# A change to a kernel

A Trainium2 kernel in raw Bass. Each change is traced through the code before it is run; then its result is given, and at the end why.

## The inputs

From the reference program:

~~~python
D_MODEL = 2048
BATCH = 1
SEQ = 256
DEPTH = 1
GDN_HEAD_DIM = 128
GDN_HEADS = D_MODEL // GDN_HEAD_DIM
GDN_WIDTH = GDN_HEADS * GDN_HEAD_DIM
CONV_K = 4
CHUNK = 64
SWA_HEAD_DIM = 64
SWA_Q_HEADS = D_MODEL // SWA_HEAD_DIM
SWA_KV_HEADS = SWA_Q_HEADS // 8
SWA_Q_WIDTH = SWA_Q_HEADS * SWA_HEAD_DIM
SWA_KV_WIDTH = SWA_KV_HEADS * SWA_HEAD_DIM
WINDOW = 128
N_BRANCH = 2
D_FF = 4 * D_MODEL
PROJ_SIZES = (3 * GDN_WIDTH, GDN_WIDTH, GDN_HEADS, GDN_HEADS, SWA_Q_WIDTH, SWA_KV_WIDTH, SWA_KV_WIDTH, N_BRANCH * D_MODEL)
D_IN = 3 * GDN_WIDTH + GDN_WIDTH + 2 * GDN_HEADS + SWA_Q_WIDTH + 2 * SWA_KV_WIDTH + N_BRANCH * D_MODEL
NORM_EPS = 1e-6
kernel_name = "hybrid_gdn_swa_gated_parallel_trunk"
_drawn_inputs = setup_inputs
def setup_inputs(seed: int = 0) -> dict:
    key = jax.random.key(seed)
    ks = jax.random.split(key, 16)
    f32 = jnp.float32
    nrm = lambda k, shape, scale: jax.random.normal(k, shape, f32) * scale
    dt = jnp.exp(jax.random.uniform(ks[5], (DEPTH, GDN_HEADS), f32, np.log(1e-3), np.log(1e-1)))
    return {
        "x": jax.random.normal(ks[0], (BATCH, SEQ, D_MODEL), f32),
        "norm1_g": 1.0 + nrm(ks[1], (DEPTH, D_MODEL), 0.02),
        "w_in": nrm(ks[2], (DEPTH, D_MODEL, D_IN), D_MODEL ** -0.5),
        "conv_w": nrm(ks[3], (DEPTH, CONV_K, 3 * GDN_WIDTH), CONV_K ** -0.5),
        "a_log": jnp.log(jax.random.uniform(ks[4], (DEPTH, GDN_HEADS), f32, 1.0, 16.0)),
        "dt_bias": dt + jnp.log(-jnp.expm1(-dt)),
        "gdn_norm_g": 1.0 + nrm(ks[6], (DEPTH, GDN_HEAD_DIM), 0.02),
        "attn_sinks": nrm(ks[7], (DEPTH, SWA_Q_HEADS), 0.5),
        "w_branch_gdn": nrm(ks[8], (DEPTH, GDN_WIDTH, D_MODEL), GDN_WIDTH ** -0.5),
        "w_branch_swa": nrm(ks[9], (DEPTH, SWA_Q_WIDTH, D_MODEL), SWA_Q_WIDTH ** -0.5),
        "w_out": nrm(ks[10], (DEPTH, D_MODEL, D_MODEL), D_MODEL ** -0.5),
        "norm2_g": 1.0 + nrm(ks[11], (DEPTH, D_MODEL), 0.02),
        "w_ff_up": nrm(ks[12], (DEPTH, D_MODEL, D_FF), D_MODEL ** -0.5),
        "w_ff_down": nrm(ks[13], (DEPTH, D_FF, D_MODEL), D_FF ** -0.5),
        "final_norm_g": 1.0 + nrm(ks[14], (D_MODEL,), 0.02),
    }
def setup_inputs(seed=0):
    import zlib
    import numpy as np
    out = dict(_drawn_inputs(seed))
    spreads = {}
    factors = {'norm1_g': 4.347,
     'gdn_norm_g': 8.0,
     'attn_sinks': 142.203,
     'norm2_g': 12.745,
     'final_norm_g': 21.416}
    for name, (base, spread) in spreads.items():
        noise = np.random.default_rng([zlib.crc32(name.encode()), seed]).standard_normal(out[name].shape)
        drawn = base * np.exp(spread * noise) if base else spread * noise
        out[name] = jnp.asarray(drawn.astype(out[name].dtype))
    for name, factor in factors.items():
        out[name] = (out[name] * factor).astype(out[name].dtype)
    return out
~~~

## The kernel

This version passes the check below. Parts that the changes do not touch are left out, as marked.

~~~python
from contextlib import ExitStack
import concourse.bass as bass
from concourse import mybir
import numpy as np
ALU = mybir.AluOpType
ACT = mybir.ActivationFunctionType
F32 = mybir.dt.float32
F32R = mybir.dt.float32r
U32 = mybir.dt.uint32
AX_X = mybir.AxisListType.X
P = 128
T = 256
NT = T // P
D = 2048
KT = D // P
DFF = 4 * D
NB = 512
HG = 4
NG = 4
C = 64
NCH = T // C
U = NT * HG
HQ = 8
CK = 2
CPO = KT // CK
RING = 4
# ... lines 27 to 33 left out
OUT_WO = OUT_MIX2 + 8
OUT_FF = OUT_WO + 4
FF_UP, FF_DOWN = 8, 4
CH_FF = OUT_FF * CPO
CH_HALF = FF_UP * CPO + FF_DOWN * 2 * CPO
N_CHUNKS = CH_FF + 2 * CH_HALF
G, BETA, BHALF, K_OUT, K_DEC, DCOL, Q_OUT, CHDEC0, CHDEC1 = range(9)
# ... lines 41 to 55 stand in the diff
DVE_CW, DVE_PAR = -23, 0
DVE_TAPS = {ITEM_K: (-5, 0, 4), ITEM_Q: (8, 8, 11)}
# ... lines 58 to 70 stand in the diff
Q = 32
UP_T, UP_HI, UP_LO = range(0, 8), 10, 13
PAIR_T, PAIR_HI, PAIR_LO = range(0, 8), (10, 12), (12, 14)
BIAS, EXPS, PNORM = (2, 5, 18, 21), (4, 7, 20, 23), (8, 11, 24, 27)
OS_HI, OS_LO = (8, 24), (9, 25)
def hybrid_trunk(nc, x, weights, w_ba, colp_d, rowp_d, masks_d, dist_d, fgain_d, out):
    with ExitStack() as ctx:
        def sb(name, shape, dt=F32, where=ctx):
            return where.enter_context(nc.sbuf_tensor(name, shape, dt))
        def sem(name):
            return ctx.enter_context(nc.semaphore(name))
# ... lines 82 to 97 left out
        with ExitStack() as mixers:
            og_hi = sb("og_hi", [P, KT, T], F32R, mixers)
            og_lo = sb("og_lo", [P, KT, T], F32R, mixers)
            with ExitStack() as gdn:
                rawg = sb("rawg", [P, 4, NT, NB], where=gdn)
                cT = sb("cT", [P, HG, T], where=gdn)
                vb = sb("vb", [P, NT, NB], where=gdn)
# ... lines 105 to 110 left out
                S = sb("S", [P, HG, P], where=gdn)
# ... lines 112 to 114 left out
                rg = sb("rg", [P, 5, 8], where=gdn)
# ... lines 116 to 135 left out
        J = ctx.enter_context(nc.psum_tensor("J", [P, 4, NB], F32))
        ident, tri, chunk_ones, ones = (masks[:, i * P:(i + 1) * P] for i in range(4))
        (tri64, eye64, upi, up, nlow1, nup1, *levels) = (
            masks[:, 4 * P + i * C:4 * P + (i + 1) * C] for i in range(16))
# ... lines 140 to 145 stand in the diff
        chunk_sel = colp[:, 225:227]
        dt_bias, a_log = rowp[:, 0:32], rowp[:, 32:64]
        slopes, sinks = rowp[:, 64:96], rowp[:, 96:128]
        def row_scale(k, t):
            return stat[:, 16 + 2 * k + t:17 + 2 * k + t]
        Q_SCALE, GATE_SCALE = 3, 4
# ... lines 152 to 158 left out
        kU, qU = (kqf[:, i * HG * T:(i + 1) * HG * T] for i in range(2))
        vU = qn[:].rearrange("p t n -> p (t n)")
# ... lines 161 to 171 left out
        qn3, kn3, vb3 = (a[:].rearrange("p t (h e) -> p (t h) e", h=HG) for a in (qn, kn, vb))
# ... lines 173 to 177 left out
        ba = vb[:].rearrange("p t n -> p (t n)")
        baT = kn[0:64, 0, 0:T]
        kdup = rawg[:, 0]
        def by_quarter(a):
            return a.rearrange("p (q m i) -> p m q i", q=P // Q, m=HG)
        def by_head(a):
# ... lines 184 to 196 stand in the diff
            return a.rearrange("p (a b) c -> p b a c", b=2)
        level_out = J[:, 0:2, 0:U * C // 2].rearrange("p b (a c) -> p b a c", c=C)
        def scu(kind):
            return scg[:, kind * U:(kind + 1) * U]
# ... lines 201 to 211 left out
        ident_in, colp_in = sem("ident_in"), sem("colp_in")
        params_in, x_in, x_back, raw_in = sem("params_in"), [sem(f"x_in{i}") for i in range(5)], [sem(f"x_back{i}") for i in range(4)], [sem(f"raw_in{i}") for i in range(RING)]
        hi_ready, lo_ready, chunk_used = sem("hi_ready"), sem("lo_ready"), sem("chunk_used")
        ssq_x, sum_link, sum_ready, half_ready, r_x = (
            sem(n) for n in ("ssq_x", "sum_link", "sum_ready", "half_ready", "r_x"))
        turn_T, turn_hi, turn_lo = sem("turn_T"), sem("turn_hi"), sem("turn_lo")
        wba_ready, ba_done, baT_ready, ba_T, ba_link, ba_act = (
            sem(n) for n in ("wba_ready", "ba_done", "baT_ready", "ba_T", "ba_link", "ba_act"))
# ... lines 220 to 225 stand in the diff
            sem(n) for n in ("vb_done", "nsq_done", "nssq_done", "nr_link", "nr_done", "norm_done"))
        inv_link, beta_done, beta_rows = sem("inv_link"), sem("beta_done"), sem("beta_rows")
        nq_done = sem("nq_done")
        rows_rhs, rows_done, arg_done, exp_done, mask_done = (
            sem(n) for n in ("rows_rhs", "rows_done", "arg_done", "exp_done", "mask_done"))
        kk_done, kqp_done, kqm_done, at_ready, x0_link, xu_link, u0_ready, bt_ready, vpass, w_ready, zpass, inv_done, solve_set = (
            sem(n) for n in ("kk_done", "kqp_done", "kqm_done", "at_ready", "x0_link", "xu_link", "u0_ready", "bt_ready", "vpass", "w_ready", "zpass", "inv_done", "solve_set"))
# ... lines 233 to 240 stand in the diff
            sem(n) for n in ("score_done", "bias_done", "pick_link", "max_link", "negm_done", "exps_done"))
        p_T, pT_copied, own_cut, prev_cut, pv_done, l_link, prob_done = (sem(n) for n in ("p_T", "pT_copied", "own_cut", "prev_cut", "pv_done", "l_link", "prob_done"))
        os_hi_done, os_lo_done = sem("os_hi_done"), sem("os_lo_done")
        gate_done, merged, merge_link = sem("gate_done"), sem("merged"), sem("merge_link")
        relu_done, relu_sq, up_T, act_hi_done, act_lo_done = (
            sem(n) for n in ("relu_done", "relu_sq", "up_T", "act_hi_done", "act_lo_done"))
        x_added, y_dve, y_act, y_out = sem("x_added"), sem("y_dve"), sem("y_act"), sem("y_out")
        half_used, half_added, nat_ready, nat_link = (sem(n) for n in ("half_used", "half_added", "nat_ready", "nat_link"))
        block = ctx.enter_context(nc.Block())
        @block.sync
        def _(sp):
            for i in range(4):
                sp.dma_start(raw[:, i], weights[i]).then_inc(raw_in[i], 16)
                for n in ((0, 1) if i == 0 else (i + 1,)):
                    cols = X_COLS[n]
                    sp.dma_start(xres[:, :, cols], x[:, :, cols]).then_inc(x_in[n], 16)
            def front_write(k):
                w, n = divmod(k, 3)
                sp.wait_ge(rawg_a, 4 * w + n + 1)
                sp.wait_ge(rawg_d, 4 * w + n + 1)
                if k > 1:
                    sp.wait_ge(front_T, k - 1)
# ... lines 263 to 275 stand in the diff
                                front_write(3 * w + n)
                            if c == 4 * CPO * w + SP_BACK[n]:
                                front_read(3 * w + n)
                    sp.wait_ge(lo_ready, c - RING + 1)
                    sp.dma_start(raw[:, c % RING], weights[c]).then_inc(raw_in[c % RING], 16)
            def stream(a, b):
                with sp.Fori(a, b) as q:
                    for i in range(RING):
                        sp.wait_ge(lo_ready, RING * q + (i - RING + 1))
# ... lines 285 to 296 stand in the diff
                for n, i in enumerate((0, 1, 3)):
                    sp.wait_ge(y_dve, 3 * t + n + 1)
                    sp.dma_start(out[:, t, i * NB:(i + 1) * NB], nat[:, t, i * NB:(i + 1) * NB]).then_inc(y_out, 16)
            sp.wait_ge(y_out, 16 * 4 * NT)
        @block.tensor
        def _(pe):
            mm, tr = nc.tensor.matmul, nc.tensor.transpose
# ... lines 304 to 317 left out
            def output(c0, par, aT_hi, aT_lo, free, jobs=None, nch=CPO, h0=0, before=None, end=None, fine=None):
                for c in range(nch if end is None else end):
                    if before:
                        before(c)
                    pe.wait_ge(lo_ready, c0 + (c + 1))
                    if c == 0:
                        for s_free, v in free:
                            if not isinstance(v, int) or v > 0:
                                pe.wait_ge(s_free, v)
                    for k in range(CK):
                        for t in range(NT):
                            last = product(par, t, aT_hi, aT_lo, c, k, c == 0 and k == 0, c == nch - 1 and k == CK - 1)
                            if k == CK - 1 and t == NT - 1:
                                last.then_inc(chunk_used, 1)
                            if fine:
                                fine(NT * (h0 + c * CK + k) + t)
                        if jobs:
                            jobs(h0 + c * CK + k)
# ... lines 336 to 346 left out
            def turn_units(b0, src, done):
                for u in range(U):
                    ins = tr(J[:, b0 + u // HG, (u % HG) * P:(u % HG + 1) * P], src[:, u * P:(u + 1) * P], ident)
                ins.then_inc(done, 1)
            def k_step(s, g):
                if s == PE_BACK[ITEM_K]:
                    pe.wait_ge(silu_done, 4 * g + 1)
# ... lines 354 to 356 left out
            def spread(even, odd, lhs, rhs, done):
                for a in range(U // 2):
                    for b, bank in enumerate((even, odd)):
                        for ck in range(2):
                            r, to = rows(ck), rows(ck ^ b)
                            ins = mm(J[to, bank, a * C:(a + 1) * C], lhs[r, 2 * a + b], rhs[r, 2 * a + b],
                                     start=True, stop=True)
                ins.then_inc(done, 1)
            def square(done):
# ... lines 366 to 370 left out
                ins.then_inc(done, 1)
            def inner(bank, other, done):
                for u in range(U):
                    c, m = divmod(u, 2)
                    for par in range(2):
                        kc = head(kU, c, 2 * m + par)
                        oc = head(qU, c, 2 * m + par) if other else kc
                        ins = mm(J[rows(par), bank, u * C:(u + 1) * C], kc, oc, start=True, stop=True)
                ins.then_inc(done, 1)
            def gdn_step(s, g):
# ... lines 381 to 387 stand in the diff
                    pe.wait_ge(rows_rhs, 2 * g + 2)
                    mm(J[:, 1], chunk_ones, mat(M_B0), start=True, stop=True)
                    inner(0, False, kk_done)
# ... lines 391 to 399 stand in the diff
                for lv in range(LEVELS):
                    if s == PE_INV_V[lv]:
# ... lines 402 to 410 left out
                if s == PE_QT:
                    pe.wait_ge(inv_done, LEVELS * (g + 1))
                    pe.wait_ge(vb_done, g + 1)
                    pe.wait_ge(kqm_done, g + 1)
                    spread(3, 2, mat(M_X), mat(M_KQ), qt_done)
                for c in range(NCH):
                    if s == PE_P1[c]:
                        pe.wait_ge(s_ready, (NCH - 1) * g + c)
                        pe.wait_ge(silu_done, 4 * g + 2)
                        if c > 1:
                            pe.wait_ge(o_done, NCH * g + (NCH + c))
# ... lines 422 to 427 left out
                    if s == PE_P2[c]:
# ... lines 429 to 431 left out
                        else:
                            pe.wait_ge(rh_done, (NCH - 1) * g + c)
# ... lines 434 to 440 left out
                    if s == PE_P3[c]:
                        pe.wait_ge(vo_done, NCH * g + (c + 1))
                        if c == 0:
                            pe.wait_ge(norm_done, g + 1)
                        for m in range(2):
                            for par in range(2):
# ... lines 447 to 458 stand in the diff
                for m in range(HG):
                    for t in range(NT):
                        ins = tr(J[:, m, (2 + t) * P:(3 + t) * P],
                                 xres[:, t, j * NB + m * P:j * NB + (m + 1) * P], ident)
# ... lines 463 to 616 left out
        def _(act):
# ... lines 618 to 626 left out
            def output(q0, jobs, epilogue, nch=CPO, h0=0, turned=None):
                for c in range(nch):
                    split(q0, c + AHEAD)
                    if turned is not None and c + 2 < CPO:
                        turn(turned, c + 2)
                    for k in range(CK):
                        if jobs:
                            jobs(h0 + c * CK + k)
                epilogue()
            def turn(k, i):
                dst = og_hi if k == 1 else hT_hi
                act.wait_ge(turn_T, 8 * k + i + 1)
                if k == 1:
                    A(dst[:, 2 * i:2 * i + 2, :], J[:, i % 4].rearrange("p (a t) -> p a t", a=2), ACT.Copy,
                      scale=0.5).then_inc(turn_hi, 1)
                    return
                for kk in range(2):
                    ins = A(dst[:, 2 * i + kk, :], J[:, i % 4, kk * T:(kk + 1) * T], ACT.Copy,
                            scale=gain_cols[k][:, 2 * i + kk:2 * i + kk + 1])
# ... lines 646 to 664 left out
                return job
            def conv(n, g, dst):
                act.wait_ge(front_T, 3 * g + (n + 1))
# ... lines 668 to 678 stand in the diff
                    act.wait_ge(cw_ready, g + 1)
# ... lines 680 to 688 stand in the diff
                    act.wait_ge(arg_done, g + 1)
                    A(mat(M_X), mat(M_X), ACT.Exp)
                    A(mat(M_U), mat(M_U), ACT.Exp, scale=-1.0).then_inc(exp_done, 1)
                if h == ACT_CONV[ITEM_Q]:
                    conv(ITEM_Q, g, qnT)
                if h == ACT_NORM:
                    act.wait_ge(par_ready, g + 1)
                    act.wait_ge(nsq_done, 2 * g + 1)
                    for u in range(U):
                        ins = A(kn3[:, u], J[:, u // HG, (u % HG) * P:(u % HG + 1) * P], ACT.Copy, scale=scu(K_DEC)[:, u:u + 1])
                    ins.then_inc(norm_done, 1)
                if h == ACT_TANH[ITEM_Q]:
# ... lines 701 to 707 stand in the diff
                    act.wait_ge(conv_tap, 9 * g + 9)
                    A(vbT, cT[:], ACT.Tanh, scale=0.5).then_inc(tanh_done, 1)
                if h == ACT_SOLVE:
                    act.wait_ge(inv_done, LEVELS * g + (LEVELS - 1))
                    A(solve[:, 0::2, 0], uq[:, 0::2], ACT.Copy)
                    for r, at in halves():
                        ins = A(solve[r, 1::2, 0], uq[at, 1::2], ACT.Copy)
                    ins.then_inc(solve_set, 1)
                if h == ACT_Z:
                    act.wait_ge(silu_done, 4 * g + 3)
# ... lines 718 to 720 left out
                    A(zs2, z_raw, ACT.Tanh, scale=0.5).then_inc(tanh_done, 1)
# ... lines 722 to 728 left out
                for c in range(NCH):
                    if h == ACT_VO[c]:
                        act.wait_ge(p2_done, NCH * g + (c + 1))
                        A(VO[:, 0:2 * P], J[:, 1, 0:2 * P], ACT.Copy).then_inc(vo_done, 1)
                        if c == 0:
                            A(vU[:, 0:2 * P], J[:, 3, 0:2 * P], ACT.Copy).then_inc(o_done, 1)
                        else:
                            A(VO[:, 2 * P:4 * P], J[:, 3, 0:2 * P], ACT.Copy).then_inc(vq_done, 1)
                for t in range(NT):
                    if h == ACT_OSQ[t]:
                        act.wait_ge(qt_done, g + 1)
                        act.wait_ge(o_done, NCH * g + (NCH + 2 * t + 2))
# ... lines 741 to 752 stand in the diff
                A(qTs[:, 0:2].rearrange("p a (t q) -> p a t q", t=NT), spare(0).rearrange("p a (t q) -> p a t q", t=NT),
                  ACT.Copy).then_inc(qT_a, 1)
            def take_values(n):
                act.wait_ge(pv_done, n + 1)
                act.wait_ge(bias_done, min(2 * n + 4, 4 * PAIRS))
                for a in range(2):
                    ins = A(os_hi[:, 2 * n + a].rearrange("p (t q) -> p t q", t=NT), J[:, 2 * a:2 * a + 2, 3 * P:4 * P], ACT.Copy)
                ins.then_inc(os_hi_done, 1)
            def swa_step(h, j):
                if j == 0 and h == 0:
                    take_q(0)
                for i in range(PAIRS):
                    n, a = divmod(PAIRS * j + i, 2)
                    if h == EXPS[i]:
# ... lines 767 to 769 left out
                        for pb in range(2):
                            s, w = 2 * i + pb, 2 * a + pb
                            A(prob[:, w, 0:P], sbuf_s[:, w, 0:P], ACT.Exp, bias=negm[:, s, 0:1], accum_out=lsum[:, s, 0:1])
                            A(prob[:, w, P:2 * P], sbuf_s[:, w, P:2 * P], ACT.Exp, bias=negm[:, s, 1:2],
                              accum_out=lsum[:, s, 1:2])
# ... lines 775 to 799 left out
            def decay_step(h):
# ... lines 801 to 807 left out
                if h == 17:
                    act.wait_ge(params_in, 48)
                    A(wba_hi, w_ba_sb, ACT.Copy).then_inc(wba_ready, 1)
                if h == 22:
# ... lines 812 to 817 left out
                    A(e, e, ACT.Exp, scale=-1.0).then_inc(ba_act, 1)
# ... lines 819 to 829 left out
            def read(q_end, ops):
                def f():
                    act.wait_ge(chunk_used, RING * q_end)
                    ops()
                return f
            def window(q0, jobs):
                for n in range(4):
# ... lines 837 to 842 stand in the diff
                                    r, to = halves()[ck][0], halves()[par][1]
                                    ins = A(z_units[to, 2 * ck:2 * ck + 2],
                                            acc[r, n % 2, 0].rearrange("p (m a e) -> p a m e", m=2, a=2)[:, par], ACT.Copy,
                                            scale=row_scale(0, 0)[r])
                            ins.then_inc(rawg_a, 1)
                        else:
                            A(by_quarter(rawg[:, n, 0]), by_head(acc[:, n % 2, 0]), ACT.Copy,
                              scale=row_scale(0, 0)).then_inc(rawg_a, 1)
                    output(q0 + n * (CPO // RING), jobs, read(q0 + (n + 1) * (CPO // RING), ops), h0=16 * n,
                           turned=0 if q0 == 0 and n == 0 else None)
            def first_step(h):
                decay_step(h)
# ... lines 855 to 860 stand in the diff
            window(0, first_step)
# ... lines 862 to 867 stand in the diff
                    for b in range(2):
                        ins = A(kT[:, 2 * b:2 * b + 2], J[:, b].rearrange("p (a t) -> p a t", a=2), ACT.Copy)
                    ins.then_inc(kT_done, 1)
            for n in range(5):
                def ops(n=n):
                    if n == 0:
                        act.wait_ge(conv_tap, 9 * (NG - 1) + 3)
                        A(kdup[:, 0].rearrange("p (k d c) -> p k d c", k=4, d=2),
                          acc[:, 0, 0, 0:T].rearrange("p (k c) -> p k c", k=4).unsqueeze(2).broadcast_to([P, 4, 2, C]), ACT.Copy,
                          scale=row_scale(0, 0))
                        A(vs[:, 0], acc[:, 0, 0, T:2 * T], ACT.Copy, scale=row_scale(0, 0)).then_inc(kv_a, 1)
                    else:
                        A(xres[:, 0, (n - 1) * NB:n * NB], acc[:, n % 2, 0], ACT.Copy,
                          scale=row_scale(Q_SCALE, 0)).then_inc(sq_a, 1)
                q = (OUT_SWA + n) * (CPO // RING)
                output(q, kv_step, read(q + CPO // RING, ops), h0=16 * n)
            def gate(par, k):
                def ops():
# ... lines 886 to 891 left out
            act.wait_ge(og_lo_done, 2 * NG + 2)
# ... lines 893 to 913 left out
            def relu(p, par, k, skip):
                def ops():
# ... lines 916 to 929 left out
            for hf in range(2):
                q0, r0 = (CH_FF + hf * CH_HALF) // RING, FF_UP * hf
# ... lines 932 to 956 left out
        def _(dve):
            V = nc.vector
            tt, ts, stt = V.tensor_tensor, V.tensor_scalar, V.scalar_tensor_tensor
# ... lines 960 to 965 left out
            def output(q0, jobs, epilogue, nch=CPO, h0=0, turned=None):
                for c in range(nch):
                    split(q0, c + AHEAD)
                    if turned is not None and c + 2 < CPO:
                        turn(turned, c + 2)
                    for k in range(CK):
                        if jobs:
                            jobs(h0 + c * CK + k)
                epilogue()
            def turn(k, i):
                hi, lo = (og_hi, og_lo) if k == 1 else (hT_hi, hT_lo)
# ... lines 977 to 992 left out
            def silu(dst, src):
# ... lines 994 to 996 left out
                ins.then_inc(silu_done, 1)
# ... lines 998 to 1000 left out
            def write_xu(lv, g):
# ... lines 1002 to 1004 left out
                if lv < LEVELS - 1:
                    V.copy_predicated(uq[:, 0::2], over(upper, U // 2), level_out[:, 0])
                    for r, to in halves():
                        ins = V.copy_predicated(uq[to, 1::2], over(upper[r], U // 2), level_out[r, 1])
                else:
                    dve.wait_ge(solve_set, g + 1)
                    ins = V.copy_predicated(by_parity(solve[:, :, 0]), over(upper, U, 2), level_out)
                ins.then_inc(inv_done, 1)
            def take_front(n, g):
                k = 3 * g + n
                dve.wait_ge(front_in, 16 * 8 * (k + 1))
                V.transpose(front(n).rearrange("p m (b j) -> p b m j", j=Q),
                            fronts[k % 2].rearrange("p (b m i) -> p b m i", m=HG, i=Q)).then_inc(front_T, 1)
            def k_step(h, g):
                for n in (ITEM_K, ITEM_Q, ITEM_V):
                    if h == DVE_FRONT[n] - STEPS:
                        take_front(n, g)
                if h == DVE_CW:
                    V.tensor_copy(cwg[:], conv_w[:, :, bass.ds(g * HG, HG), :]).then_inc(cw_ready, 1)
                for s in (1, 2, 3):
                    if h == DVE_TAPS[ITEM_K][s - 1]:
                        tap(ITEM_K, s, g, cT)
                if h == DVE_SILU[ITEM_K]:
                    dve.wait_ge(tanh_done, 4 * g + 1)
                    silu(kU, cT)
            def gdn_step(h, g):
                if h == DVE_PAR:
# ... lines 1032 to 1034 left out
                    V.tensor_copy(scg[:, 0:7 * U].rearrange("p (k m) -> p k m", m=2),
                                  scall[:, 0:7 * 32].rearrange("p (k m) -> p k m", m=8)[:, :, bass.ds(g * 2, 2)]).then_inc(par_ready, 1)
                k_step(h, g)
                if h == DVE_ROWS:
                    dve.wait_ge(rows_done, g + 1)
                    tt(mat(M_V), J[:, 2].rearrange("p (u c) -> p u c", u=U), wide(scu(DCOL), C), ALU.subtract).then_inc(x0_link, 1)
# ... lines 1041 to 1043 left out
                if h == DVE_NK:
                    dve.wait_ge(nsq_done, 2 * g + 1)
                    ts(rg[:, 0], rg[:, 0], 1.0, 4 * EPS, ALU.mult, ALU.add).then_inc(nssq_done, 1)
# ... lines 1047 to 1090 left out
                if h == DVE_KQM:
                    dve.wait_ge(kqp_done, g + 1)
                    dve.wait_ge(mask_done, 5 * g + 1)
                    tt(mat(M_KQ), J[:, 3].rearrange("p (u c) -> p u c", u=U), mat(M_KQ), ALU.mult).then_inc(kqm_done, 1)
                if h == DVE_NQ:
                    dve.wait_ge(nsq_done, 2 * g + 2)
                    f = 4 * EPS * P
                    for r, to in halves():
                        ins = ts(rg[to, 3], rg[r, 1], f, 4 * EPS * f, ALU.mult, ALU.add)
# ... lines 1100 to 1109 stand in the diff
                                 wide(scu(BHALF)[:, t * HG:(t + 1) * HG], P), ALU.mult)
                    ins.then_inc(vb_done, 1)
                if h == DVE_Z:
                    dve.wait_ge(tanh_done, 4 * g + 4)
                    stt(out=zs2, in0=zs2, scalar=1.0, in1=z_raw, op0=ALU.add, op1=ALU.mult).then_inc(silu_done, 1)
                for c in range(NCH):
                    if h == DVE_RH[c]:
                        dve.wait_ge(p1_done, (NCH - 1) * g + c)
# ... lines 1118 to 1124 left out
                    if h == DVE_O[c]:
                        dve.wait_ge(vq_done, (NCH - 1) * g + c)
# ... lines 1127 to 1131 left out
                    if h == DVE_S[c]:
                        dve.wait_ge(p3_done, 3 * g + (c + 1))
                        if c == 0:
                            V.tensor_copy(S[:, 0::2], J[:, 2, 0:2 * P].rearrange("p (m e) -> p m e", m=2))
                            V.tensor_copy(S[:, 1::2], J[:, 1, 2 * P:4 * P].rearrange("p (m e) -> p m e", m=2)).then_inc(s_ready, 1)
                            continue
                        dve.wait_ge(s_ready, (NCH - 1) * g + c)
# ... lines 1139 to 1141 left out
                        ins.then_inc(s_ready, 1)
                if h == DVE_OSUM:
                    dve.wait_ge(osq_done, 2 * g + 2)
                    dve.wait_ge(nq_done, g + 1)
                    stt(out=rg[:, 2], in0=rg[:, 2], scalar=4.0 / P, in1=rg[:, 3], op0=ALU.mult, op1=ALU.add).then_inc(ossq_done, 1)
                if h == DVE_OSCALE:
                    dve.wait_ge(or_done, g + 1)
                    dve.wait_ge(silu_done, 4 * g + 4)
# ... lines 1150 to 1164 stand in the diff
                V.tensor_copy(qTs[:, 2:4].rearrange("p a (t q) -> p a t q", t=NT),
                              spare(1).rearrange("p a (t q) -> p a t q", t=NT)).then_inc(qT_d, 1)
            def take_values(n):
                dve.wait_ge(os_hi_done, n + 1)
                for a in range(2):
                    hi, lo = (o[:, 2 * n + a].rearrange("p (t q) -> p t q", t=NT) for o in (os_hi, os_lo))
                    ins = tt(lo, J[:, 2 * a:2 * a + 2, 3 * P:4 * P], hi.bitcast(F32), ALU.subtract)
# ... lines 1172 to 1238 left out
            def quarter(dst, src, n):
                to, at = divmod(n, P // Q)
# ... lines 1241 to 1263 left out
            def decay_step(h):
# ... lines 1265 to 1292 left out
                if h == 32:
                    dve.wait_ge(ba_act, 5)
                    dve.wait_ge(ba_link, 5)
                    tt(flat(K_DEC), J[:, 1, 32:64], flat(DCOL), ALU.subtract).then_inc(ba_link, 1)
                    V.memset(S[:, 0:2], 0.0).then_inc(og_lo_done, 2)
                    V.memset(S[:, 2:4], 0.0).then_inc(o_done, NCH)
                    stt(out=flat(K_OUT), in0=flat(K_OUT), scalar=-1.0, in1=flat(BETA), op0=ALU.mult, op1=ALU.mult
                        ).then_inc(ba_link, 1)
                if h == 34:
# ... lines 1302 to 1305 left out
                    for par in range(2):
                        for ck in range(2):
                            r, to = halves()[ck][0], halves()[par]
                            of = sc.rearrange("p k t (m a) -> p a k t m", a=2)[r, par]
                            dst = sc_units.rearrange("p k (t a) m -> p a k t m", a=2)[:, ck]
# ... lines 1311 to 1313 left out
            def read(q_end, ops):
                def f():
                    dve.wait_ge(chunk_used, RING * q_end)
                    ops()
                return f
            def window(q0, jobs):
                for n in range(4):
# ... lines 1321 to 1326 stand in the diff
                                    r, to = halves()[ck][0], halves()[par][1]
                                    ins = ts(z_units[to, 4 + 2 * ck:4 + 2 * ck + 2],
                                             acc[r, n % 2, 1].rearrange("p (m a e) -> p a m e", m=2, a=2)[:, par],
                                             row_scale(0, 1)[r], None, ALU.mult)
                            ins.then_inc(rawg_d, 1)
                        else:
                            ts(by_quarter(rawg[:, n, 1]), by_head(acc[:, n % 2, 1]), row_scale(0, 1), None,
                               ALU.mult).then_inc(rawg_d, 1)
                    output(q0 + n * (CPO // RING), jobs, read(q0 + (n + 1) * (CPO // RING), ops), h0=16 * n,
                           turned=0 if q0 == 0 and n == 0 else None)
            def first_step(h):
                decay_step(h)
# ... lines 1339 to 1350 stand in the diff
                        dve.wait_ge(conv_0, 3 * (NG - 1) + 1)
                        ts(kdup[:, 1].rearrange("p (k d c) -> p k d c", k=4, d=2),
                           acc[:, 0, 1, 0:T].rearrange("p (k c) -> p k c", k=4).unsqueeze(2).broadcast_to([P, 4, 2, C]),
                           row_scale(0, 1), None, ALU.mult)
                        ts(vs[:, 1], acc[:, 0, 1, T:2 * T], row_scale(0, 1), None, ALU.mult).then_inc(kv_d, 1)
                    else:
# ... lines 1357 to 1363 stand in the diff
                    dve.wait_ge(gate_done, j + 1)
                    dve.wait_ge(q_T, j + 1)
                    for t in range(NT):
                        ins = stt(out=xres[:, t, bass.ds(j * NB, NB)], in0=gb[:, t], scalar=1.0, in1=acc[:, 0, t],
                                  op0=ALU.add, op1=ALU.mult)
                    ins.then_inc(merged, 1)
                output(q, lambda h, j=j: swa_step(h, j), lambda: None, h0=0)
# ... lines 1371 to 1374 left out
            for j in range(4):
                q = j * 4 + OUT_MIX2 * 2
                def merge(j=j):
# ... lines 1378 to 1382 left out
                    dst = xres[:, :, j * NB:(j + 1) * NB]
                    tt(dst, dst, gb[:], ALU.add).then_inc(merged, 1)
                output(q, turn_pair(1, j - 1, merged, 4 + j) if j else last_values, lambda: None)
                output(q + 2, None, read(q + 4, merge))
            def add_x(col, back=None):
                def make(par):
                    def ops():
                        if back is not None:
                            dve.wait_ge(x_back[back], 16)
                        for t in range(NT):
                            dst = xres[:, t, col]
# ... lines 1394 to 1401 left out
            def square(p, k):
                def ops():
# ... lines 1404 to 1423 left out
            for hf in range(2):
                q0, r0 = (CH_FF + hf * CH_HALF) // RING, FF_UP * hf
# ... lines 1426 to 1535 left out
def kernel(**inputs):
# ... lines 1537 to 1546 left out
    stream = []
# ... lines 1548 to 1589 left out
~~~

## The check

Each version is built for the chip and then run in the instruction-level simulator with its race detector on. The run must end, and the outputs must be finite and agree with the reference within bounds. A version can fail by a data race, a semaphore race, a deadlock, NaN or inf, wrong values, a read of memory that it has not written, or a refusal by the build. The simulator fills memory that was never written with NaN and refuses most reads of bytes that still belong to an earlier tile.

## Change 1, to the kernel above

~~~diff
--- before.py
+++ after.py
@@ -41,15 +41,15 @@
 M_AT, M_X, M_U, M_V, M_B0, M_B1, M_KQ = range(7)
 ITEM_K, ITEM_Q, ITEM_V, ITEM_Z = range(4)
 BANK = {ITEM_K: 0, ITEM_Q: 2, ITEM_V: 2}
-PE_BACK = {ITEM_K: 17, ITEM_Q: 49, ITEM_V: 80}
-PE_ROWS, PE_KK, PE_KQ, PE_QT, PE_OT = 11, 29, 46, 82, 124
+PE_BACK = {ITEM_K: 17, ITEM_V: 80}
+PE_ROWS, PE_KK, PE_KQ, PE_QT = 11, 29, 46, 82
 PE_INV_V = (46, 50, 55, 67, 72)
 PE_INV_U = (48, 52, 61, 69, 75)
 PE_P1, PE_P2, PE_P3 = (None, 92, 101, 109), (85, 95, 105, 111), (86, 96, 106, None)
 ACT_CONV = {ITEM_K: -5, ITEM_Q: 9, ITEM_V: 26}
 ACT_TANH = {ITEM_K: 5, ITEM_Q: 19, ITEM_V: 35}
-ACT_NSQ = {ITEM_K: 8, ITEM_Q: 22}
-ACT_EXP, ACT_NORM, ACT_Z, ACT_QT, ACT_OT = 7, 9, 40, 38, 62
+ACT_NSQ = {ITEM_K: 8, ITEM_Q: 36}
+ACT_EXP, ACT_NORM, ACT_Z, ACT_QT = 7, 9, 40, 38
 ACT_SOLVE = 33
 ACT_VO = (39, 47, 52, 55)
 ACT_OSQ = (48, 56)
@@ -58,13 +58,15 @@
 DVE_TAP_V = 30
 DVE_FRONT = {ITEM_K: 37, ITEM_Q: 46, ITEM_V: 61}
 SP_OUT, SP_BACK = (17, 25, 33), (19, 27, 35)
+SP_Q, SP_O, SP_DIST = (20, 22), (38, 40), 4
 DVE_SILU = {ITEM_K: 5, ITEM_Q: 16, ITEM_V: 33}
-DVE_ROWS, DVE_NK, DVE_KK, DVE_EYE, DVE_KQM, DVE_NQ, DVE_VB, DVE_Z = 4, 7, 14, 17, 18, 23, 35, 41
+DVE_ROWS, DVE_NK, DVE_KK, DVE_EYE, DVE_KQM, DVE_NQ, DVE_VB, DVE_Z = 4, 7, 14, 17, 18, 40, 35, 41
 DVE_W = (18, 22, 26)
 DVE_INV = (20, 24, 29)
 DVE_W3, DVE_X4 = 31, 34
 DVE_RH, DVE_O, DVE_S = (None, 44, 51, 53), (None, 44, 52, 55), (38, 44, 52, None)
-DVE_OSUM, DVE_OSCALE, DVE_OT = 56, 56, 63
+DVE_OSUM, DVE_OSCALE, DVE_BACK_Q, DVE_OT = 56, 56, 19, 58
+OG_AT = (77, 77, 77, 72)
 STEPS, HALVES = 64, 128
 PAIRS, QUADS = HQ // 2, HQ // 4
 SWA_MIXED, SWA_TURN = (2, 18), (13, 29)
@@ -140,6 +142,8 @@
         up_level, low_level = levels[:LEVELS], levels[LEVELS:]
         fronts = [a[:, 12:16].rearrange("p a t -> p (a t)").bitcast(F32) for a in (og_hi, og_lo)]
         bounce = [nc.dram_tensor(f"bounce{i}", (P, NT * NB), F32, kind="Internal").ap() for i in range(2)]
+        q_bounce, o_bounce = (nc.dram_tensor(f"{i}_bounce", (P, U * P), F32, kind="Internal").ap() for i in "qo")
+        q_rows = fronts[1]
         conv_w = colp[:, 0:192].rearrange("p (k n c) -> p k n c", k=3, c=4)
         gain_cols = (colp[:, 192:192 + KT], None, colp[:, 192 + KT:192 + 2 * KT])
         gdn_gain = colp[:, 224:225]
@@ -184,13 +188,17 @@
             return a.rearrange("p (m q i) -> p m q i", q=P // Q, m=HG)
         def front(n):
             return rawg[:, n].rearrange("p t n -> p (t n)").rearrange("p (h t) -> p h t", h=HG)
+        def o_rows(g):
+            return fronts[1] if g < NG - 1 else rawg[:, ITEM_V].rearrange("p t n -> p (t n)")
         def mat(i):
             return mats[:, i]
         def s_new(hd):
             m, par = divmod(hd, 2)
             return J[:, 1, (2 + m) * P:(3 + m) * P] if par else J[:, 2, m * P:(m + 1) * P]
         def og_head(og, g, hd):
-            return og[:, bass.ds(g * HG + hd, 1), :].rearrange("p a (c k) -> p (a c) k", c=NCH)
+            return og[:, g * HG + hd].rearrange("p (c a j) -> p c a j", c=NCH, j=Q)
+        def o_turned(g, m, par):
+            return o_rows(g).rearrange("p (b a c m j) -> p b m c a j", b=2, a=2, c=NCH, m=2)[:, par, m]
         uq = zs2[:, 0:U * C].rearrange("p (u c) -> p u c", u=U)
         osq = [mat(i).rearrange("p (h a) c -> p h (a c)", h=HG) for i in (M_KQ, M_AT)]
         def by_parity(a):
@@ -220,6 +228,7 @@
         g_ready, decay_done, sc_ready = sem("g_ready"), sem("decay_done"), sem("sc_ready")
         rawg_a, rawg_d, cw_ready, par_ready = sem("rawg_a"), sem("rawg_d"), sem("cw_ready"), sem("par_ready")
         front_out, front_in, front_T = sem("front_out"), sem("front_in"), sem("front_T")
+        q_T32, q_out, q_in, o_T32, o_out, o_in = (sem(n) for n in ("q_T32", "q_out", "q_in", "o_T32", "o_out", "o_in"))
         conv_0, conv_tap, tanh_done, silu_done, back_T = (
             sem(n) for n in ("conv_0", "conv_tap", "tanh_done", "silu_done", "back_T"))
         vb_done, nsq_done, nssq_done, nr_link, nr_done, norm_done = (
@@ -233,8 +242,8 @@
         qt_done, qt_copied = sem("qt_done"), sem("qt_copied")
         s_ready, p1_done, rh_done, p2_done, vo_done, vq_done, o_done, p3_done = (
             sem(n) for n in ("s_ready", "p1_done", "rh_done", "p2_done", "vo_done", "vq_done", "o_done", "p3_done"))
-        osq_done, ossq_done, or_done, on_done, o_T, og_hi_done, og_lo_done = (
-            sem(n) for n in ("osq_done", "ossq_done", "or_done", "on_done", "o_T", "og_hi_done", "og_lo_done"))
+        osq_done, ossq_done, or_done, on_done, og_hi_done, og_lo_done = (
+            sem(n) for n in ("osq_done", "ossq_done", "or_done", "on_done", "og_hi_done", "og_lo_done"))
         kv_a, kv_d, kv_T, kT_done, sq_a, sq_d = (sem(n) for n in ("kv_a", "kv_d", "kv_T", "kT_done", "sq_a", "sq_d"))
         dist_in, q_T, qT_a, qT_d = (sem(n) for n in ("dist_in", "q_T", "qT_a", "qT_d"))
         score_done, bias_done, pick_link, max_link, negm_done, exps_done = (
@@ -263,13 +272,34 @@
                 sp.dma_start(bounce[k % 2], rawg[:, n].rearrange("p t n -> p (t n)")).then_inc(front_out, 16)
             def front_read(k):
                 sp.wait_ge(front_out, 16 * (k + 1))
+                if k > 2 and k % 3 == ITEM_Q:
+                    sp.wait_ge(nsq_done, 2 * (k // 3))
                 kept = bounce[k % 2].rearrange("(q j) (t p f) -> j p t q f", j=Q, t=NT, p=P // Q)
                 for p in range(P // Q):
                     for t in range(NT):
                         sp.dma_start(fronts[k % 2][p * Q:(p + 1) * Q].rearrange("j (t q f) -> j t q f", t=NT, q=P // Q)[:, t],
                                      kept[:, p, t]).then_inc(front_in, 16)
+            def quarters(dst, kept, done):
+                for to in range(P // Q):
+                    sp.dma_start(dst[to * Q:(to + 1) * Q].rearrange("i (r f) -> i r f", r=P // Q),
+                                 kept.rearrange("(r i) (p f) -> i p r f", i=Q, p=P // Q)[:, to]).then_inc(done, 16)
+            def turn_back(c, g):
+                if c == SP_Q[0]:
+                    sp.wait_ge(q_T32, g + 1)
+                    sp.dma_start(q_bounce, rawg[:, ITEM_Q].rearrange("p t n -> p (t n)")).then_inc(q_out, 16)
+                if c == SP_Q[1]:
+                    sp.wait_ge(q_out, 16 * (g + 1))
+                    quarters(q_rows, q_bounce, q_in)
+                if c == SP_O[0]:
+                    sp.wait_ge(o_T32, g + 1)
+                    sp.dma_start(o_bounce, vb[:].rearrange("p t n -> p (t n)")).then_inc(o_out, 16)
+                if c == SP_O[1]:
+                    sp.wait_ge(o_out, 16 * (g + 1))
+                    quarters(o_rows(g), o_bounce, o_in)
             def groups(a, b):
                 for c in range(a, b):
+                    for g in range(NG):
+                        turn_back(c - 4 * CPO * (g + 1), g)
                     for n in range(3):
                         for w in range(NG):
                             if c == 4 * CPO * w + SP_OUT[n]:
@@ -285,12 +315,10 @@
                         sp.dma_start(raw[:, i], weights[bass.ds(RING * q + i, 1)].rearrange(
                             "a p n -> p (a n)")).then_inc(raw_in[i], 16)
             first_swa = OUT_MIX1 * CPO // RING
-            last_front = 4 * CPO * (NG - 1) + SP_BACK[ITEM_V] + 1
-            groups(RING, last_front)
-            stream(last_front // RING, first_swa)
+            groups(RING, RING * first_swa + SP_DIST)
             sp.wait_ge(og_lo_done, 2 * NG + 2)
             sp.dma_start(dist[:], dist_d).then_inc(dist_in, 16)
-            stream(first_swa, OUT_FF * CPO // RING)
+            stream(first_swa + SP_DIST // RING, OUT_FF * CPO // RING)
             sp.dma_start(fgain[:], fgain_d).then_inc(dist_in, 16)
             stream(OUT_FF * CPO // RING, N_CHUNKS // RING)
             for t in range(NT):
@@ -381,7 +409,8 @@
                 k_step(s, g)
                 if s == PE_ROWS:
                     pe.wait_ge(rows_rhs, 2 * g + 1)
-                    pe.wait_ge(og_lo_done, 2 * g + 2)
+                    if g:
+                        pe.wait_ge(s_ready, (NCH - 1) * g)
                     mm(J[:, 2], chunk_ones, mat(M_B0), start=True, stop=True).then_inc(rows_done, 1)
                 if s == PE_KK:
                     pe.wait_ge(norm_done, g + 1)
@@ -391,9 +420,6 @@
                 if s == PE_KQ:
                     pe.wait_ge(silu_done, 4 * g + 2)
                     inner(3, True, kqp_done)
-                if s == PE_BACK[ITEM_Q]:
-                    pe.wait_ge(kqm_done, g + 1)
-                    turn_units(2, qU, back_T)
                 if s == PE_BACK[ITEM_V]:
                     pe.wait_ge(silu_done, 4 * g + 3)
                     turn_units(2, vU, back_T)
@@ -447,12 +473,6 @@
                                 r = rows(par)
                                 ins = mm(s_new(2 * m + par), kn3[r, 2 * c + m], VO[r, m * P:(m + 1) * P], start=True, stop=True)
                         ins.then_inc(p3_done, 1)
-                if s == PE_OT:
-                    pe.wait_ge(on_done, g + 1)
-                    for u in range(U):
-                        c, m = divmod(u, 2)
-                        ins = tr(J[:, 2 + m, c * P:(c + 1) * P], qn3[:, u], ident)
-                    ins.then_inc(o_T, 1)
             def turn_q(j):
                 pe.wait_ge(sq_a, j + 1)
                 pe.wait_ge(sq_d, j + 1)
@@ -668,11 +688,17 @@
                 for m in range(HG):
                     ins = A(dst[:, m], front(n)[:, m], ACT.Copy, scale=cwg[:, n, m, 3:4])
                 ins.then_inc(conv_0, 1)
-            def norm_squares(n, g, dst3, i):
-                act.wait_ge(back_T, 3 * g + (n + 1))
+            def norm_squares(g):
+                act.wait_ge(back_T, 2 * g + 1)
                 for u in range(U):
-                    ins = A(dst3[:, u], J[:, BANK[n] + u // HG, (u % HG) * P:(u % HG + 1) * P], ACT.Square,
-                            accum_out=rg[:, i, u:u + 1])
+                    ins = A(kn3[:, u], J[:, u // HG, (u % HG) * P:(u % HG + 1) * P], ACT.Square,
+                            accum_out=rg[:, 0, u:u + 1])
+                ins.then_inc(nsq_done, 1)
+            def q_squares(g):
+                act.wait_ge(q_in, 16 * (P // Q) * (g + 1))
+                of = q_rows.rearrange("p (q u i) -> p u q i", q=P // Q, u=U)
+                for u in range(U):
+                    ins = A(of[:, u].bitcast(F32R), of[:, u], ACT.Square, accum_out=rg[:, 1, u:u + 1])
                 ins.then_inc(nsq_done, 1)
             def k_step(h, g):
                 if h == ACT_CONV[ITEM_K]:
@@ -680,9 +706,11 @@
                     conv(ITEM_K, g, cT)
                 if h == ACT_TANH[ITEM_K]:
                     act.wait_ge(conv_tap, 9 * g + 3)
+                    if g:
+                        act.wait_ge(o_out, 16 * g)
                     A(vbT, cT[:], ACT.Tanh, scale=0.5).then_inc(tanh_done, 1)
                 if h == ACT_NSQ[ITEM_K]:
-                    norm_squares(ITEM_K, g, kn3, 0)
+                    norm_squares(g)
             def gdn_step(h, g):
                 k_step(h, g)
                 if h == ACT_EXP:
@@ -701,7 +729,7 @@
                     act.wait_ge(conv_tap, 9 * g + 6)
                     A(vbT, qnT, ACT.Tanh, scale=0.5).then_inc(tanh_done, 1)
                 if h == ACT_NSQ[ITEM_Q]:
-                    norm_squares(ITEM_Q, g, qn3, 1)
+                    q_squares(g)
                 if h == ACT_CONV[ITEM_V]:
                     conv(ITEM_V, g, cT)
                 if h == ACT_TANH[ITEM_V]:
@@ -741,12 +769,12 @@
                         for u in range(t * HG, (t + 1) * HG):
                             ins = A(osq[t][:, u % HG], qn3[:, u], ACT.Square, accum_out=rg[:, 2, u:u + 1])
                         ins.then_inc(osq_done, 1)
-                if h == ACT_OT:
-                    act.wait_ge(o_T, g + 1)
+            def og_step(h, g):
+                if g >= 0 and h == OG_AT[g]:
+                    act.wait_ge(o_in, 16 * (P // Q) * (g + 1))
                     for b in range(2):
-                        src = J[:, 2 + b].rearrange("p (c a k) -> p a c k", c=NCH, a=2)
                         for par in range(2):
-                            ins = A(og_head(og_hi, g, 2 * b + par), src[:, 1 - par], ACT.Copy, scale=gdn_gain)
+                            ins = A(og_head(og_hi, g, 2 * b + par), o_turned(g, b, par), ACT.Copy, scale=gdn_gain)
                         ins.then_inc(og_hi_done, 1)
             def take_q(j):
                 act.wait_ge(q_T, j + 1)
@@ -837,6 +865,8 @@
                     def ops(n=n):
                         if q0 == 0 and n == 0:
                             act.wait_ge(r_x, 3)
+                        if q0 and n == ITEM_Q:
+                            act.wait_ge(q_out, 16 * (q0 // CPO))
                         if n == ITEM_Z:
                             for ck in range(2):
                                 for par in range(2):
@@ -855,6 +885,7 @@
                 k_step(h - STEPS, 0)
             def steps(w):
                 def job(h):
+                    og_step(h + STEPS, w - 2)
                     gdn_step(h, w - 1)
                     k_step(h - STEPS, w)
                 return job
@@ -862,6 +893,8 @@
             for w in range(1, NG):
                 window(w * CPO, steps(w))
             def kv_step(h):
+                og_step(h + STEPS, NG - 2)
+                og_step(h, NG - 1)
                 gdn_step(h, NG - 1)
                 if h == 66:
                     act.wait_ge(kv_T, 1)
@@ -1100,10 +1133,9 @@
                     ins.then_inc(nq_done, 1)
                 if h == DVE_SILU[ITEM_V]:
                     dve.wait_ge(tanh_done, 4 * g + 3)
-                    dve.wait_ge(nsq_done, 2 * g + 2)
                     silu(vU, cT)
                 if h == DVE_VB:
-                    dve.wait_ge(back_T, 3 * g + 3)
+                    dve.wait_ge(back_T, 2 * g + 2)
                     dve.wait_ge(nr_done, g + 1)
                     for t in range(NT):
                         ins = tt(vb3[:, t * HG:(t + 1) * HG], J[:, 2 + t].rearrange("p (h e) -> p h e", h=HG),
@@ -1150,15 +1182,23 @@
                     for u in range(U):
                         ins = stt(out=qn3[:, u], in0=qn3[:, u], scalar=rg[:, 2, u:u + 1], in1=zs3[:, u], op0=ALU.mult, op1=ALU.mult)
                     ins.then_inc(on_done, 1)
+                if h == DVE_BACK_Q:
+                    dve.wait_ge(silu_done, 4 * g + 2)
+                    V.transpose(rawg[:, ITEM_Q].rearrange("p t n -> p (t n)").rearrange("p (r u i) -> p r u i", r=P // Q, u=U),
+                                qU.rearrange("p (u r j) -> p r u j", r=P // Q, u=U)).then_inc(q_T32, 1)
                 if h == DVE_OT:
-                    dve.wait_ge(o_T, g + 1)
+                    dve.wait_ge(on_done, g + 1)
+                    V.transpose(vb[:].rearrange("p t n -> p (t n)").rearrange("p (q u j) -> p q u j", q=P // Q, u=U),
+                                vU.rearrange("p (u q i) -> p q u i", q=P // Q, u=U)).then_inc(o_T32, 1)
+            def og_step(h, g):
+                if g >= 0 and h == OG_AT[g]:
                     for b in range(2):
                         dve.wait_ge(og_hi_done, 2 * g + (b + 1))
-                        src = J[:, 2 + b].rearrange("p (c a k) -> p a c k", c=NCH, a=2)
                         for par in range(2):
                             hi, lo = (og_head(o, g, 2 * b + par) for o in (og_hi, og_lo))
-                            ins = stt(out=lo, in0=src[:, 1 - par], scalar=gdn_gain, in1=hi.bitcast(F32),
-                                      op0=ALU.mult, op1=ALU.subtract)
+                            for a in range(2):
+                                ins = stt(out=lo[:, :, a], in0=o_turned(g, b, par)[:, :, a], scalar=gdn_gain,
+                                          in1=hi[:, :, a].bitcast(F32), op0=ALU.mult, op1=ALU.subtract)
                         ins.then_inc(og_lo_done, 1)
             def take_q(j):
                 dve.wait_ge(q_T, j + 1)
@@ -1321,6 +1361,8 @@
                     def ops(n=n):
                         if q0 == 0 and n == 0:
                             dve.wait_ge(r_x, 3)
+                        if q0 and n == ITEM_Q:
+                            dve.wait_ge(q_out, 16 * (q0 // CPO))
                         if n == ITEM_Z:
                             for ck in range(2):
                                 for par in range(2):
@@ -1339,12 +1381,17 @@
                 k_step(h - STEPS, 0)
             def steps(w):
                 def job(h):
+                    og_step(h + STEPS, w - 2)
                     gdn_step(h, w - 1)
                     k_step(h - STEPS, w)
                 return job
             window(0, first_step)
             for w in range(1, NG):
                 window(w * CPO, steps(w))
+            def last_step(h):
+                og_step(h + STEPS, NG - 2)
+                og_step(h, NG - 1)
+                gdn_step(h, NG - 1)
             for n in range(5):
                 def ops(n=n):
                     if n == 0:
@@ -1357,7 +1404,7 @@
                         ts(xres[:, 1, (n - 1) * NB:n * NB], acc[:, n % 2, 1], row_scale(Q_SCALE, 1), None,
                            ALU.mult).then_inc(sq_d, 1)
                 q = (OUT_SWA + n) * (CPO // RING)
-                output(q, lambda h: gdn_step(h, NG - 1), read(q + CPO // RING, ops), h0=16 * n)
+                output(q, last_step, read(q + CPO // RING, ops), h0=16 * n)
             for j in range(4):
                 q = j * 4 + OUT_MIX1 * 2
                 def merge(j=j):
~~~

### Trace

1. Hunks in order.
- Constants: `PE_BACK[ITEM_Q]`, `PE_OT` and `ACT_OT` go. `ACT_NSQ[ITEM_Q]` moves 22 to 36, `DVE_NQ` 23 to 40, `DVE_OT` 63 to 58. `SP_Q`, `SP_O`, `SP_DIST`, `DVE_BACK_Q` and `OG_AT` are new.
- DRAM: `q_bounce`, `o_bounce`. `q_rows = fronts[1]`, which is `og_lo[:, 12:16]`.
- `o_rows(g)` is `fronts[1]` for g below 3, else `rawg[:, ITEM_V]`. `og_head` and `o_turned` get new views.
- Semaphores: `q_T32, q_out, q_in, o_T32, o_out, o_in` added, `o_T` removed.
- SP: `front_read` gains an `nsq_done` wait; `quarters` and `turn_back` are new; `groups` runs to `RING * first_swa + SP_DIST`.
- PE: the rows wait moves from `og_lo_done` to `s_ready`; Q turns and output turns are removed.
- ACT: `q_squares` reads `q_rows`; new `o_out`, `q_out` and `o_in` waits; `og_step` added.
- DVE: `back_T` becomes 2 per group; new transposes into `rawg[:, ITEM_Q]` and `vb`; `og_step`; a `q_out` wait before Q's raw write.

2. Chunk arithmetic. CPO = KT // CK = 16 // 2 = 8, so a window is 32 chunks and 64 steps, two steps per chunk. `window(w * CPO, steps(w))` runs `gdn_step(h, w - 1)` and `k_step(h - STEPS, w)`. Local step h belongs to local chunk h // 2.

3. Does Q's turn have its data before the DMA? For g = 0 the work is in window 1. DVE at step 19 waits `silu_done` 2, transposes `qU` into `rawg[:, ITEM_Q]` and increments `q_T32`. SP at c = 32 + 20 = 52 waits `q_T32` 1 and writes `q_bounce`; at c = 54 it waits `q_out` 16 and issues four DMAs into `q_rows`. ACT at step 36 waits `q_in` 16 * 4 = 64. Writer and reader are joined for each group, and the full-multiple waits suit the DMA increments.

4. Can window 1's raw Q write overrun the turned copy? `if q0 and n == ITEM_Q` waits `q_out` 16 * (8 // 8) = 16 on both ACT and DVE, so the bounce DMA has finished reading `rawg[:, ITEM_Q]`. That write follows local chunk 15. SP reaches c = 52 once c = 51 has passed `lo_ready` 48, meaning global chunk 47, local 15, is split. Both engines split chunk c + AHEAD before the epilogue, so no circle forms there.

5. Who else lives in `fronts[1]` around c = 54? Front k = 3w + n uses `fronts[k % 2]`. Read-backs occur at c = 32w + 19, 27 and 35:
- k = 1: c = 27, slot 1.
- k = 2: c = 35, slot 0.
- k = 3: c = 51, slot 1.
- k = 4: c = 59, slot 0.
- k = 5: c = 67, slot 1.
- k = 6: c = 83, slot 0.
- k = 7: c = 91, slot 1.
- k = 9: c = 115, slot 1.

The `q_rows` fills fall at c = 54, 86, 118 and 150. Front 3 enters the same bytes three chunks before the g = 0 fill.

6. Is front 3 consumed before the fill at c = 54? Its consumer is `take_front(ITEM_K, 1)`: `if h == DVE_FRONT[n] - STEPS` gives 37 - 64, which is step 37 of window 1, in local chunk 18. It waits `front_in` 16 * 8 * 4 = 512, reads `fronts[1]` and raises `front_T` to 4. Before its fill SP needs:
- `q_T32` 1, raised by DVE at step 19, before step 37;
- `q_out` 16, the completion of a different DMA;
- the `lo_ready` wait of c = 53, which is 53 - 4 + 1 = 50, global chunk 49, local 17.

DVE calls `split(q0, c + AHEAD)` at the head of each chunk. The value of AHEAD is left out, but even at 0 local 17 is split before local 18's jobs. So `lo_ready` 50 never implies step 37.

7. Could `front_T` close it? `front_write(k)` waits `front_T` k - 1. The write at c = 49 is k = 3 and needs only 2. The next, k = 4, comes at c = 32 + 25 = 57, after the fill, and needs 3, still short of front 3's count of 4. `turn_back` has no `front_T` wait and `quarters` has none.

8. Are the two sets of DMAs ordered with each other? The eight `front_in` DMAs are issued at c = 51, the four `q_in` DMAs at c = 54, all by SP. SP waits on `front_in` nowhere between. The Trainium skill's DMA page says two DMAs through one engine or queue are not ordered in their writes and that only a completion semaphore orders them. Whatever holds between those DMAs, DVE's transpose read of `fronts[1]` against the fill is unordered. If the fill lands first, the transpose takes turned Q for group 1's K front.

9. Does the new guard cover this? `if k > 2 and k % 3 == ITEM_Q` makes k = 4 wait `nsq_done` 2. It keeps later fronts from overwriting `q_rows` before `q_squares`: for g = 1, front 7 waits `nsq_done` 4. It protects the time after the fill and says nothing of the K front before it. At g = 1 the K front is k = 6 in slot 0, so that trip is clean. At g = 2 front 9 is in slot 1 at c = 115 and the fill is at c = 118: the same exposure. At g = 3 there is no later front; front 11 (c = 131) is consumed at step 61 of window 3, before SP can reach 150.

10. `q_squares` also writes back through `A(of[:, u].bitcast(F32R), ...)`. It does so at step 36 on ACT, one step before DVE's step-37 read of front 3. ACT waits `q_in` but not `front_T`, so this is another unordered write against that read.

11. Do the output rows fare better? For g = 0, `o_rows` fills `fronts[1]` at c = 64 + 8 = 72, after `lo_ready` 68. Front 5 was consumed in window 1 at step 61. Chunk 67's split comes in window 2 if AHEAD is at most 3, and DVE's queue then puts the transpose first. `og_step` reads at step 77 - 64 = 13 of window 2, local chunk 6. The next fill is at c = 86, after `lo_ready` 82, past that step on DVE; DVE's own `og_hi_done` waits bring in ACT's reads. For g = 3, `rawg[:, ITEM_V]` is the target and no further window writes it.

12. Does a hang come earlier? Front 4's wait at c = 59 needs ACT step 36, which needs `q_in` from c = 54 and chunk splits already made. DVE step 40 then needs `nsq_done` 2. PE's `s_ready` 3g comes from the previous group's DVE work. `vb` is guarded by `o_out` before ACT's tanh. None of these printed waits forms a circle. The new DMA views keep partitions in dim 0, and the two DVE transposes work on 32-wide blocks in SBUF.

13. Weighing. The first fault met is in window 1: the g = 0 `quarters(q_rows, q_bounce, q_in)` at c = 54 against front 3 in the same `og_lo[:, 12:16]`, with neither `front_in` nor `front_T` awaited. No printed wait can order it on any schedule, so the race detector should name it. Wrong values would be only a possible consequence on some timings, and a deadlock looks unlikely. The forecast is a data race on `fronts[1]`.

Verdict before the run: it fails with a data race (chance of passing: 5 in 100).

### Result

The version failed with a data race.

~~~text
RaceCondition: Single-core race (core 0)
READ(og_lo) without proper synchronization with prior op WRITE(og_lo) that updates q_in to 16, but this READ only waited on q_in >= 0. The prior op is SDMA packets on HWDGE queue of SP (qSPDynamicHW) engines 0,1,2,3,4,5,6,7,8,9,10,11,12,13,14,15 (#96 on engine 0).
Prior Instruction I-214 :  SP DMACopy wait:S[q_out]>=16 out=[dt.float32@og_lo_set+3072:[[4096, 32], [256, 4], [1, 256]]] in=[dt.float32@q_bounce_set:[[1024, 32], [32768, 4], [1, 256]]] queue=qSPDynamicHW mode=Copy oob_is_err=True cce_op=AluOpType.bypass single_packet=False ant_dge_precooked=True  update:S[q_in]+=16
Current Instruction I-12384 : DVE StreamTranspose wait:S[front_in]>=512 out=[dt.float32@rawg_set:[[4096, 128], [32, 8], [256, 4], [1, 32]]] in=[dt.float32@og_lo_set+3072:[[4096, 128], [1, 1024]]]  update:S[front_T]++1
~~~

## Trying a fix

Step 8 found this fault: DMA I-214, a `quarters` fill into `q_rows`, is unordered against DVE I-12384, the `take_front` with `front_in` 512. A repair must make SP await `front_T` before each fill; step 9 names the same exposure at g = 2, closed by the same line.

~~~diff
--- before.py
+++ after.py
@@ -59,5 +59,5 @@
 DVE_FRONT = {ITEM_K: 37, ITEM_Q: 46, ITEM_V: 61}
 SP_OUT, SP_BACK = (17, 25, 33), (19, 27, 35)
-SP_Q, SP_O, SP_DIST = (20, 22), (38, 40), 4
+SP_Q, SP_O, SP_DIST = (20, 23), (38, 40), 4
 DVE_SILU = {ITEM_K: 5, ITEM_Q: 16, ITEM_V: 33}
 DVE_ROWS, DVE_NK, DVE_KK, DVE_EYE, DVE_KQM, DVE_NQ, DVE_VB, DVE_Z = 4, 7, 14, 17, 18, 40, 35, 41
@@ -290,4 +290,5 @@
                 if c == SP_Q[1]:
                     sp.wait_ge(q_out, 16 * (g + 1))
+                    sp.wait_ge(front_T, min(3 * g + 4, 3 * NG))
                     quarters(q_rows, q_bounce, q_in)
                 if c == SP_O[0]:
~~~

`front_T` 4 and 10 put the fills of groups 0 and 2 after the reads of fronts 3 and 9, and `q_in` carries that order to ACT's squares. The new risk is a circle: SP stops before chunk 55 while DVE reaches step 37 in chunk 50, which holds if AHEAD is at most 4. The fill moves from 54 to 55 for that margin. A hidden second fault remains possible, but passing is likely. Chance of passing: 78 in 100.

The patched version gave wrong values.

~~~text
output 0 (1, 256, 2048): relative error 1.247e+00 (under 2e-2 is asked for); farthest at (0, 206, 1217): 90.8061752319336 for -42.300872802734375
~~~

### A second try, on top of the first

The run shows the first fault gone; the race hid wrong head order. The message gives relative error 1.247e+00 against 2e-2. Before the change both output copies took `src[:, 1 - par]`: partition half 1 - par of each unit of `qn3` holds head 2m + par. The new DVE transpose and `quarters` leave `qn3` partition 32r + j, unit u, channel e at partition e and free index (r, u, j). In `o_turned` r splits into (b, a), so b is the partition half, yet the view picks `[:, par, m]`. Every even and odd head of a pair is thus swapped in `og_hi` and `og_lo`, and meets the other head's branch weights. The index must be 1 - par. Changing `o_turned` mends both engines. Q's trip, recounted, keeps position on partitions and sums all four channel quarters, so it needs no mend.

~~~diff
--- before.py
+++ after.py
@@ -199,5 +199,5 @@
             return og[:, g * HG + hd].rearrange("p (c a j) -> p c a j", c=NCH, j=Q)
         def o_turned(g, m, par):
-            return o_rows(g).rearrange("p (b a c m j) -> p b m c a j", b=2, a=2, c=NCH, m=2)[:, par, m]
+            return o_rows(g).rearrange("p (b a c m j) -> p b m c a j", b=2, a=2, c=NCH, m=2)[:, 1 - par, m]
         uq = zs2[:, 0:U * C].rearrange("p (u c) -> p u c", u=U)
         osq = [mat(i).rearrange("p (h a) c -> p h (a c)", h=HG) for i in (M_KQ, M_AT)]
~~~

Each head of a pair returns to its own rows of `og_hi` and `og_lo`, as with the removed PE turns. Shapes, counts, waits and total bytes read stay as they were in a run that ended without a race, so only values should change. The remaining risk is another wrong value in a left-out part that this swap covered, such as a use of `rg` between steps 23 and 40. Passing is very likely. Chance of passing: 93 in 100.

The patched version passed the check.

The run confirms both mends together; the patched version was not run on a chip. It cures both faults. The first try's "must make SP await `front_T` before each fill" is too strong: g = 1 waits for 7, though its K front is in slot 0, so there the wait only adds order, and g = 3 was clean; a wait on work that follows DVE's read would serve too. SP gives up running ahead of step 37. The move from 22 to 23 rests on a guess at `AHEAD` and was not tested alone.

## Why change 1 failed

The first rule is that a buffer may be refilled only after its previous tenant was read. The trace has that rightly. Before the change the same `k % 2` lines stood, but no `q_rows` lived in `fronts[1]`.

The second fault was one of index. A view that replaces an indexed read must select the same data. The removed PE turn kept the partition of `qn3` as the free index k of `src`, whose a is the partition half, and both engines took half 1 - par. In `o_turned` that half is `b`, so it too must be 1 - par. The z copies agree: `to` comes from `halves()[par][1]`. The definition of `halves` is left out, but its printed uses with `level_out` pair each half with the other. No wait bears on this, and the race stopped the first run before any output was compared.

On a chip, an early fill would feed turned Q to group 1's K front. Nothing that SP waits for before the fill follows DVE's read, so the exposure is real; not run on a chip. The swapped heads would be wrong there at any timing.

The trace in hindsight. The forecast was right about the first fault. Steps 5 to 8 decided it. Step 6 holds without the value of the left-out `AHEAD`, which steps 4 and 11 touch.

Step 10's second write, ACT's square in place, has the same cause. The patched version orders it through `q_in`, since the fill now follows DVE's read.

The trace missed the second fault. It listed `o_turned` but never compared its `[:, par, m]` with the removed `src[:, 1 - par]`. The run with the race mended gave wrong values, and the index alone turned that into a pass. Step 12 checked the new views for partitions and block width, but not for which head they pick.

To carry over. When a change parks new data in one slot of an alternating buffer, list every tenant of that slot by its real index and find, for each refill, what orders it after the last read of the previous tenant, whether a wait on that read or a wait on work that follows it. When a view replaces an indexed read, compare the old and new index, `1 - par` included.
